# A change to a kernel

A Trainium2 kernel in raw Bass. Each change is traced through the code before it is run; then its result is given, and at the end why.

## The inputs

From the reference program:

~~~python
D_MODEL = 1024
BATCH = 1
SEQ = 256
DEPTH = 1
CTX_LEN = 256
GRID_W = 64
A_HEADS = 4
A_DK = 128
A_DV = 128
A_KW = A_HEADS * A_DK
A_VW = A_HEADS * A_DV
A_CHUNK = 64
B_WIDTH = 512
HYENA_ORDER = 2
HYENA_SHORT = 3
HYENA_EMB = 33
HYENA_BANDS = (HYENA_EMB - 1) // 2
HYENA_FFN = 64
HYENA_FAST_DECAY = 0.3
HYENA_SLOW_DECAY = 1.5
HYENA_TARGET = 1e-2
HYENA_SHIFT = 0.05
HYENA_L1_EPS = 1e-6
D_FF = 2816
N_MOD = 9
RMS_EPS = 1e-6
COL_V = 0
COL_FFW = COL_V + A_VW
COL_FBW = COL_FFW + A_KW
COL_Q = COL_FBW + A_KW
COL_G = COL_Q + A_KW
COL_HY = COL_G + A_VW
COL_MERGE = COL_HY + 3 * B_WIDTH
IN_COLS = COL_MERGE + 2 * D_MODEL
DEPTH_2 = 2
CHUNK = 64
SSD_HEAD_DIM = 64
SSD_WIDTH = D_MODEL // 2
SSD_HEADS = SSD_WIDTH // SSD_HEAD_DIM
SSD_GROUPS = 2
SSD_HPG = SSD_HEADS // SSD_GROUPS
SSD_STATE = 64
SSD_CONV = 4
SSD_XBC = SSD_WIDTH + 2 * SSD_GROUPS * SSD_STATE
RWKV_HEAD_DIM = 64
RWKV_WIDTH = D_MODEL // 4
RWKV_HEADS = RWKV_WIDTH // RWKV_HEAD_DIM
RWKV_DECAY_RANK = 32
def setup_inputs(seed=0):
    out = dict(first_inputs(seed))
    for name, value in second_inputs(seed + 1).items():
        if name != "x":
            out[name + "_2"] = value
    return out
def setup_inputs(seed=0):
    import zlib
    import numpy as np
    out = dict(_drawn_inputs(seed))
    spreads = {}
    factors = {'ctx': 5.38,
     'c_ctx': 4.169,
     'hgrn_lb_logits': 8.0,
     'hyena_conv_b': 4.546,
     'hyena_freq1': 3.112,
     'hyena_freq2': 4.166,
     'ssd_conv_b_2': 4.879,
     'ssd_norm_g_2': 4.275,
     'rwkv_w2_2': 3.471,
     'rwkv_a0_2': 5.182,
     'rwkv_ln_g_2': 8.0,
     'rwkv_ln_b_2': 6.212,
     'gla_b_a_2': 4.635,
     'gla_norm_g_2': 8.0,
     'moe_b_rg_2': 8.0,
     'moe_b_re_2': 5.254}
    for name, (base, spread) in spreads.items():
        noise = np.random.default_rng([zlib.crc32(name.encode()), seed]).standard_normal(out[name].shape)
        drawn = base * np.exp(spread * noise) if base else spread * noise
        out[name] = jnp.asarray(drawn.astype(out[name].dtype))
    for name, factor in factors.items():
        out[name] = (out[name] * factor).astype(out[name].dtype)
    return out
~~~

## The kernel

This version passes the check below. Parts that the changes do not touch are left out, as marked.

~~~python
from contextlib import ExitStack
import math
import numpy as np
import concourse.bass as bass
from concourse import mybir
ALU = mybir.AluOpType
ACT = mybir.ActivationFunctionType
AX = mybir.AxisListType
F32 = mybir.dt.float32
F32R = mybir.dt.float32r
P = 128
T = 256
TT = T // P
D = 1024
DT = D // P
# ... lines 16 to 26 left out
LEVELS = 7
STAGE_SEMAPHORES = 160
# ... lines 29 to 58 left out
class SplitTiles:
    DEPTH = 4
    def __init__(self, ring, first, shapes, high, low, high_ready, low_ready, tile_used):
        self.ring, self.high_part, self.low_part = ring, high, low
        self.high_ready, self.low_ready, self.tile_used = high_ready, low_ready, tile_used
# ... lines 64 to 72 left out
    def upper(self, act, q):
# ... lines 74 to 78 left out
        act.activation(self.parts(q)[0], self.source(q), ACT.Copy).then_inc(self.high_ready, 1)
    def lower(self, dve, q):
        dve.wait_ge(self.high_ready, q + 1)
# ... lines 82 to 96 left out
def semaphores(ctx, nc, names, clear_from=STAGE_SEMAPHORES):
    sems = [ctx.enter_context(nc.semaphore(n, num=STAGE_SEMAPHORES + i)) for i, n in enumerate(names.split())]
    ctx.callback(lambda: nc.all_engine_barrier(
        sems_to_clear=range(clear_from, STAGE_SEMAPHORES + len(sems))))
    return sems
# ... lines 102 to 134 left out
def modulation(nc, t, S, ring, chunks):
    ps, ident = S["ps"], S["ident"]
    H, modv, VA, VB, VC = S["H"], S["modv"], S["VA"], S["VB"], S["VC"]
    with ExitStack() as ctx:
# ... lines 139 to 146 left out
        (ident_in, vec_in, x_in, x_ready, vec_turned, vec_out, silc_zero, c_ready, turned, turned_out, rows_out,
         folded, dve_step, *filter_sems) = semaphores(
            ctx, nc, """ident_in vec_in x_in x_ready vec_turned vec_out silc_zero c_ready turned turned_out
            mod_rows_out mod_folded mod_dve_step """ + " ".join(f"hf_{s}" for s in HyenaFilters.SEMAPHORES.split()))
        block = ctx.enter_context(nc.Block())
        step = Chain(nc.vector, dve_step)
# ... lines 153 to 214 left out
        def _(act):
            act.wait_ge(vec_out, 1)
            act.wait_ge(silc_zero, 1)
            act.activation(silc[:, :, 0:2], VA[:, VA_C:VA_C + 2 * DT].rearrange("p (s k) -> p k s", s=2),
                           ACT.Silu).then_inc(c_ready, 1)
            filters.activations(act)
# ... lines 221 to 247 left out
                w = ring.view(n, DT, CH)
                for k in range(DT):
                    g = k % 4
                    ins = pe.matmul(ps[32 * g:32 * g + 32, 5 + n % 2, :], silc[:, k, :], w[:, k, :],
                                    start=(k < 4), stop=(k >= 4))
                ins.then_inc(ring.used, 1)
                if n:
                    fold_rows(n - 1)
                if 0 <= n - FILTER_FROM < filters.STEPS:
                    filters.products(pe, n - FILTER_FROM)
            fold_rows(17)
def norm_modulate(nc, S, W, part, name, room=None):
    ps, ones, H, modv, NH, NL = S["ps"], S["ones"], S["H"], S["modv"], S["NH"], S["NL"]
    with ExitStack() as ctx:
        rstd = ctx.enter_context(nc.sbuf_tensor(f"{name}_rstd", [P, W], F32))
        N = room if room is not None else ctx.enter_context(nc.sbuf_tensor(f"{name}_n", [P, DT, W], F32))
        squares, summed, mean_ready, root_ready, dve_step, scaled, act_step, high_ready = semaphores(
            ctx, nc, " ".join(f"{name}_{s}" for s in
                              "squares summed mean_ready root_ready dve_step scaled act_step high_ready".split()))
        block = ctx.enter_context(nc.Block())
        @block.scalar
        def _(act):
            for d in range(DT):
                act.activation(N[:, d, 0:W], H[:, d, 0:W], ACT.Square).then_inc(squares, 1)
            act.wait_ge(mean_ready, 1)
            act.activation(rstd[:], rstd[:], ACT.Sqrt).then_inc(root_ready, 1)
            for d in range(DT):
                act.wait_ge(scaled, d + 1)
                for s in range(W // T):
                    v = N[:, d, s * T:(s + 1) * T]
                    ins = act.activation(v, v, ACT.Identity, scale=modv[:, s, (part + 1) * DT + d:(part + 1) * DT + d + 1],
                                         bias=modv[:, s, part * DT + d:part * DT + d + 1])
                ins.then_inc(act_step, 1)
                if d:
                    act.wait_ge(act_step, d)
                    act.activation(NH[:, d - 1, 0:W], N[:, d - 1, 0:W], ACT.Copy).then_inc(high_ready, 1)
            act.wait_ge(act_step, DT)
            act.activation(NH[:, DT - 1, 0:W], N[:, DT - 1, 0:W], ACT.Copy).then_inc(high_ready, 1)
        @block.tensor
        def _(pe):
            for d in range(DT):
                pe.wait_ge(squares, d + 1)
                ins = pe.matmul(ps[:, 0, 0:W], ones[:], N[:, d, 0:W], start=(d == 0), stop=(d == DT - 1))
            ins.then_inc(summed, 1)
        @block.vector
        def _(dve):
            step = Chain(dve, dve_step)
            dve.wait_ge(summed, 1)
            dve.tensor_scalar(rstd[:], ps[:, 0, 0:W], 1.0 / D, RMS_EPS, ALU.mult, ALU.add).then_inc(mean_ready, 1)
            dve.wait_ge(root_ready, 1)
            step(dve.reciprocal(rstd[:], rstd[:]))
            for d in range(DT):
                dve.tensor_tensor(N[:, d, 0:W], H[:, d, 0:W], rstd[:], ALU.mult).then_inc(scaled, 1)
            for d in range(DT):
                dve.wait_ge(high_ready, d + 1)
                dve.tensor_tensor(NL[:, d, 0:W], N[:, d, :], NH[:, d, 0:W].bitcast(F32), ALU.subtract)
def feed_forward(nc, S, ring, chunks, W, part, base, name):
    ps, H, NH, NL, modv = S["ps"], S["H"], S["NH"], S["NL"], S["modv"]
# ... lines 306 to 308 left out
    with ExitStack() as ctx:
        hid = ctx.enter_context(nc.sbuf_tensor(f"{name}_hid", [P, FT, W], F32))
        sg = S["X"][:].rearrange("p a (b n) -> p (a b) n", b=2)[:, :, 0:W]
        hid_high = ctx.enter_context(nc.sbuf_tensor(f"{name}_hid_high", [P, 4, W], F32R))
        hid_low = ctx.enter_context(nc.sbuf_tensor(f"{name}_hid_low", [P, 4, W], F32R))
        high_ready, low_ready, tile_used, silu_ready, hid_ready, hid_high_ready, hid_low_ready = semaphores(
            ctx, nc, " ".join(f"{name}_{s}" for s in """high_ready low_ready tile_used silu_ready hid_ready
            hid_high_ready hid_low_ready""".split()))
        block = ctx.enter_context(nc.Block())
        shapes = [(DT, P * len(tiles_of(g))) for g in range(GROUPS) for _ in range(2)] + [(8, CH), (8, CH), (6, CH)] * 2
        W_ = SplitTiles(ring, base, shapes, S["w_high"], S["w_low"], high_ready, low_ready, tile_used)
        @block.sync
        def _(sp):
            refill(sp, ring, chunks, base, FFN_CHUNKS)
        @block.tensor
        def _(pe):
            for g in range(GROUPS):
                for u in range(2):
                    if g:
                        pe.wait_ge((silu_ready, hid_ready)[u], 4 * g)
                    for k in range(DT):
                        outs = [(ps[:, 4 * u + j, 0:W], NH[:, k, 0:W], NL[:, k, 0:W]) for j in range(len(tiles_of(g)))]
                        W_.products(pe, (2 * g + u) * DT + k, outs, k == 0, k == DT - 1)
            for half in range(2):
                pe.wait_ge((silu_ready, hid_ready)[half], FT)
                for k in range(FT):
                    r = half * FT + k
                    pe.wait_ge(hid_low_ready, r + 1)
                    outs = [(ps[:, 4 * half + d, 0:W], hid_high[:, r % 4, :], hid_low[:, r % 4, :]) for d in range(4)]
                    W_.products(pe, GATED + r, outs, k == 0, k == FT - 1)
        @block.scalar
        def _(act):
            for q in range(len(W_)):
                W_.upper(act, q)
                g, at = divmod(q, 2 * DT)
                if q < GATED and at == DT + 4:
                    act.wait_ge(tile_used, (2 * g + 1) * DT)
                    if g:
                        act.wait_ge(hid_ready, 4 * g)
                    for i in tiles_of(g):
                        act.activation(sg[:, i % 4, :], ps[:, i % 4, 0:W], ACT.Silu).then_inc(silu_ready, 1)
                if q >= GATED:
                    r = q - GATED
                    act.wait_ge(hid_ready, r % FT + 1)
                    act.activation(hid_high[:, r % 4, :], hid[:, r % FT, :], ACT.Copy).then_inc(hid_high_ready, 1)
        @block.vector
        def _(dve):
            def add_output(half):
                dve.wait_ge(tile_used, GATED + (half + 1) * FT)
                for d in range(4):
                    m = 4 * half + d
                    for s in range(W // T):
# ... lines 361 to 363 left out
            for q in range(len(W_)):
# ... lines 365 to 371 left out
                if 0 <= g < GROUPS and at == 4:
                    dve.wait_ge(tile_used, (2 * g + 2) * DT)
                    for i in tiles_of(g):
                        dve.wait_ge(silu_ready, i + 1)
                        dve.tensor_tensor(hid[:, i, :], sg[:, i % 4, :], ps[:, 4 + i % 4, 0:W],
# ... lines 377 to 383 left out
def input_projection(nc, S, ring, chunks):
    ps, NH, NL = S["ps"], S["NH"], S["NL"]
    V, SG, MG, Q, G, HY = S["V"], S["SG"], S["MG"], S["Q"], S["G"], S["HY"]
    with ExitStack() as ctx:
        high_ready, low_ready, tile_used, act_out, dve_out = semaphores(
            ctx, nc, "win_high_ready win_low_ready win_tile_used win_act_out win_dve_out")
        block = ctx.enter_context(nc.Block())
        W_ = SplitTiles(ring, C_WIN, [(DT, CH)] * len(WIN_KINDS), S["w_high"], S["w_low"], high_ready, low_ready, tile_used)
        by_dve = [kind in DVE_KINDS for kind, _ in WIN_KINDS]
        bank = lambda c, j: 4 * (c % 2) + j
        @block.sync
        def _(sp):
            refill(sp, ring, chunks, C_WIN, 12)
        @block.tensor
        def _(pe):
            for c, (kind, _) in enumerate(WIN_KINDS):
                if c >= 2:
                    pe.wait_ge(dve_out if by_dve[c - 2] else act_out, by_dve[:c - 1].count(by_dve[c - 2]))
                W = 2 * T if kind in ("f0", "f1") else T
                for k in range(DT):
                    if kind == "v":
                        outs = [(ps[:, bank(c, j), :], NH[:, k, j * P:(j + 1) * P], NL[:, k, j * P:(j + 1) * P])
                                for j in range(2 * TT)]
                    else:
                        outs = [(ps[:, bank(c, j), 0:W], NH[:, k, 0:W], NL[:, k, 0:W]) for j in range(4)]
                    W_.products(pe, c * DT + k, outs, k == 0, k == DT - 1, tokens_out=(kind == "v"))
# ... lines 410 to 456 left out
def hgrn2(nc, S):
    ps, ident, ones, VA, VB = S["ps"], S["ident"], S["ones"], S["VA"], S["VB"]
    V, SG, Q, G = S["V"], S["SG"], S["Q"], S["G"]
    NL = LEVELS + 1
    with ExitStack() as ctx:
# ... lines 462 to 464 left out
        cum = S["N"][:].rearrange("p (r h) t -> p r h t", r=2)
        keep = sb("keep", [P, T])
        EB = sb("EB", [P, 2, NL, T])
        prod = sb("prod", [P, 2, NL * P])
# ... lines 469 to 475 left out
        (lb_diff, lb_ready, masks_in, f_ready, log_ready, cum_ready, diff_ready, e_ready, ctx_decay, eb_ready, kd_ready,
         q_decay, kd_turned, kdt_ready, s0_made, s0_out, scores, prod_ready, cross_done, o_done, sq_ready,
         summed, mean_ready, root_ready, head_done, act_step, dve_step, pool_step) = semaphores(
            ctx, nc, " ".join(f"hg_{s}" for s in """lb_diff lb_ready masks_in f_ready log_ready cum_ready diff_ready
            e_ready ctx_decay eb_ready kd_ready q_decay kd_turned kdt_ready s0_made s0_out scores prod_ready
            cross_done o_done sq_ready summed mean_ready root_ready head_done act_step dve_step pool_step""".split()))
        block = ctx.enter_context(nc.Block())
        HD = [(h, r) for h in range(HEADS_A) for r in range(2)]
        @block.sync
        def _(sp):
            sp.dma_start(masks[:], S["t"]["c_masks"].rearrange("p (r l c) -> p r l c", r=2, l=NL)).then_inc(masks_in, 16)
        @block.vector
        def _(dve):
            step = Chain(dve, dve_step)
# ... lines 490 to 512 left out
            def merge_kq(x):
                h, r = HD[x]
                dve.wait_ge(e_ready, x + 1)
                for l in range(NL):
                    s = 1 << l
                    e = EB[:, x % 2, l, :].rearrange("p (n two s) -> p n two s", two=2, s=s)
# ... lines 519 to 535 left out
            def mask(x):
                h, r = HD[x]
                for tt in range(TT):
# ... lines 539 to 543 left out
                    dve.tensor_tensor(prod[:, y % 2, :], ps[:, 2 * (y % 2):2 * (y % 2) + 2, :].rearrange("p a b -> p (a b)"),
# ... lines 545 to 549 left out
            def normalise(h):
                dve.wait_ge(summed, h + 1)
                dve.tensor_scalar(rs, ps[:, 7, 0:T], 1.0 / P, RMS_EPS, ALU.mult, ALU.add).then_inc(mean_ready, 1)
                dve.wait_ge(root_ready, h + 1)
# ... lines 554 to 565 left out
        def _(pool):
            pool.wait_ge(cum_ready, 1)
            for x, (h, r) in enumerate(HD):
                if x >= 2:
                    pool.wait_ge(scores, 3 * (x - 1))
                for l in range(NL):
                    ins = block_differences(pool, EB[:, x % 2, l, :], cum[:, r, h, 0:T], 2 << l, r)
                ins.then_inc(diff_ready, 1)
        @block.scalar
        def _(act):
            def norm_act(h):
                act.wait_ge(cross_done, 3 * (2 * h + 2))
                act.activation(sq, ps[:, 5 + h % 2, 0:T], ACT.Square).then_inc(sq_ready, 1)
                act.wait_ge(mean_ready, h + 1)
                act.activation(rs, rs, ACT.Sqrt).then_inc(root_ready, 1)
# ... lines 581 to 586 left out
            for x, (h, r) in enumerate(HD):
                act.wait_ge(diff_ready, x + 1)
                act.activation(EB[:, x % 2], EB[:, x % 2], ACT.Exp).then_inc(e_ready, 1)
# ... lines 590 to 599 left out
        def _(pe):
            def state_part(x):
                h, r = HD[x]
                pe.wait_ge(kd_ready, x + 1)
                if x >= 1:
                    pe.wait_ge(s0_out, 2 * x)
                for s in range(TT):
                    ins = pe.transpose(ps[:, 4, s * P:(s + 1) * P], kd[:, x % 2, s * P:(s + 1) * P], ident[:])
                ins.then_inc(kd_turned, 1)
                pe.wait_ge(kdt_ready, x + 1)
                for s in range(TT):
                    ins = pe.matmul(ps[:, 4, T:T + P], kdt[:, x % 2, s * P:(s + 1) * P],
                                    V[:, TT + s, h * P:(h + 1) * P], start=(s == 0), stop=(s == TT - 1))
                ins.then_inc(s0_made, 1)
            def score_part(x):
                h, r = HD[x]
                pe.wait_ge(eb_ready, x + 1)
                for tt in range(TT):
# ... lines 618 to 621 left out
                    for l in range(NL):
                        a, b = (SG[:, r, h, c], Q[:, h, c]) if l == 0 else (EB[:, x % 2, l - 1, c],) * 2
# ... lines 624 to 628 left out
                pe.matmul(ps[:, 4, T + P:T + 2 * P], EB[:, x % 2, NL - 1, early], EB[:, x % 2, NL - 1, late],
                          start=True, stop=True).then_inc(scores, 1)
            def out_part(x):
# ... lines 632 to 638 left out
                for tt in range(TT):
                    y = 2 * x + tt
                    pe.wait_ge(prod_ready, y + 1)
                    for l in range(NL):
                        ins = pe.matmul(ps[:, bank, tt * P:(tt + 1) * P], V[:, tt, h * P:(h + 1) * P],
                                        prod[:, y % 2, l * P:(l + 1) * P], start=False, stop=False, skip_group_check=True)
                    ins.then_inc(cross_done, 1)
                early, late = (1, 0) if r else (0, 1)
                pe.wait_ge(s0_out, 2 * x + 2)
                pe.matmul(ps[:, bank, late * P:(late + 1) * P], V[:, early, h * P:(h + 1) * P], cross[:, x % 2, :],
                          start=False, stop=(r == 1), skip_group_check=True).then_inc(cross_done, 1)
            def norm_part(h):
                pe.wait_ge(sq_ready, h + 1)
                if h >= 1:
                    pe.wait_ge(mean_ready, h)
                pe.matmul(ps[:, 7, 0:T], ones[:], sq, start=True, stop=True).then_inc(summed, 1)
            pe.wait_ge(masks_in, 16)
            for x in range(8):
                state_part(x)
                score_part(x)
                out_part(x)
                if x % 2 == 1 and x >= 3:
                    norm_part(x // 2 - 1)
            norm_part(3)
TWO_PI_PARTS = (6.28125, 0.0019353071693331003, 2 * math.pi - 6.28125 - 0.0019353071693331003)
ROUND = 1.5 * 2.0 ** 23
PI_INSIDE = 3.1415925
class HyenaFilters:
    SEMAPHORES = "consts lin arg_ready sin_ready taps_lin taps_ready mag_ready mag_read scaled spectrum spectrum_out stored"
    STEPS = 14
    def __init__(self, ctx, nc, S, sems, dve_step):
        sb = lambda n, s: ctx.enter_context(nc.sbuf_tensor(f"hf_{n}", s, F32))
        self.S, self.dve_step = S, dve_step
        (self.consts, self.lin, self.arg_ready, self.sin_ready, self.taps_lin, self.taps_ready, self.mag_ready,
         self.mag_read, self.scaled, self.spectrum, self.spectrum_out, self.stored) = sems
        self.KS = sb("KS", [P, 2, 4, BW])
        self.CF, self.CG, self.window = (sb(n, [P, TT, CH]) for n in ("CF", "CG", "window"))
        self.feat = sb("feat", [33, T])
        self.w1, self.w2, self.w3 = sb("w1", [33, 64]), sb("w2", [64, 64]), sb("w3", [64, 4 * BW])
# ... lines 678 to 687 left out
    def products(self, pe, i):
        ps, hid = self.S["ps"], self.hid
# ... lines 690 to 706 left out
        elif k == 1:
            if o:
                pe.wait_ge(self.scaled, 1)
# ... lines 710 to 713 left out
        else:
            m = k - 2
            pe.wait_ge(self.scaled, o + 1)
# ... lines 717 to 721 left out
    def arithmetic(self, dve, i):
        ps, VC, hk, arg, rnd, rn = self.S["ps"], self.S["VC"], self.hk, self.arg, self.rnd, self.rn
        if i < 2:
            dve.wait_ge(self.lin, i + 1)
            b, fr = VC[:, 2 * i:2 * i + 1], VC[:, 2 * i + 1:2 * i + 2]
            self.dve_step(dve.tensor_scalar(arg[:], ps[0:64, 7, 0:T], b, fr, ALU.add, ALU.mult))
            self.dve_step(dve.tensor_scalar(rnd[:], arg[:], 1.0 / (2 * math.pi), ROUND, ALU.mult, ALU.add))
            self.dve_step(dve.tensor_scalar(rnd[:], rnd[:], ROUND, None, ALU.subtract))
            for part in TWO_PI_PARTS:
                self.dve_step(dve.scalar_tensor_tensor(arg[:], rnd[:], -part, arg[:], ALU.mult, ALU.add))
# ... lines 732 to 740 left out
        elif k == 1:
            dve.wait_ge(self.mag_read, 4 * o + 4)
            self.dve_step(dve.tensor_scalar(rn[:], ps[:, 7, :], HYENA_L1_EPS, None, ALU.add))
            self.dve_step(dve.reciprocal(rn[:], rn[:]))
            dve.wait_ge(self.taps_ready, 4 * o + 4)
            dve.tensor_tensor(hk, hk, rn[:].unsqueeze(1).to_broadcast([P, 4, BW]), ALU.mult).then_inc(self.scaled, 1)
    def activations(self, act):
        ps, KS, hk = self.S["ps"], self.KS, self.hk
# ... lines 749 to 751 left out
        for o in range(2):
# ... lines 753 to 757 left out
            for m in range(4):
                act.wait_ge(self.spectrum, 4 * o + m + 1)
                act.activation(KS[:, o, m, :], ps[:, 1 + m, :], ACT.Copy).then_inc(self.spectrum_out, 1)
            act.wait_ge(self.spectrum_out, 4 * (o + 1))
            act.dma_start(self.S["spectra"][:, o], KS[:, o]).then_inc(self.stored, 16)
def hyena_mix(nc, S):
    ps, ident, VA, VB, HY = S["ps"], S["ident"], S["VA"], S["VB"], S["HY"]
    KS, OB, t = S["SG"][:], S["Q"], S["t"]
    with ExitStack() as ctx:
        sb = lambda n, s: ctx.enter_context(nc.sbuf_tensor(f"hm_{n}", s, F32))
        u3 = S["N"][:].rearrange("p d t -> p (d t)")[:, 0:12 * T].rearrange("p (c t) -> p c t", c=12)
# ... lines 769 to 772 left out
        bases_in, spectra_in, z_ready, turned, zt_ready, spectrum, y_ready, conv_done, dve_step = semaphores(
            ctx, nc, " ".join(f"hm_{s}" for s in "bases_in spectra_in z_ready turned zt_ready spectrum y_ready conv_done dve_step".split()))
        block = ctx.enter_context(nc.Block())
        @block.sync
        def _(sp):
            sp.dma_start(CF[:], t["c_cf"].rearrange("(a p) n -> p a n", p=P)).then_inc(bases_in, 16)
            for o in range(2):
                sp.dma_start(KS[:, o], S["spectra"][:, o]).then_inc(spectra_in, 16)
            sp.dma_start(CI[:], t["c_ci"].rearrange("(a p) n -> p a n", p=P)).then_inc(bases_in, 16)
        @block.vector
        def _(dve):
            step = Chain(dve, dve_step)
# ... lines 785 to 845 left out
def merge_heads(nc, S, ring, chunks):
    ps, H, MG, modv = S["ps"], S["H"], S["MG"], S["modv"]
    OA, OB, Y = S["G"], S["Q"], S["N"]
    with ExitStack() as ctx:
        ta = ctx.enter_context(nc.sbuf_tensor("mh_ta", [P, 2, 2, T], F32))
        pair_ready, ta_done, y_ready, out_ready, h_done, dve_step = semaphores(
            ctx, nc, " ".join(f"mh_{s}" for s in "pair_ready ta_done y_ready out_ready h_done dve_step".split()))
        block = ctx.enter_context(nc.Block())
        @block.sync
        def _(sp):
            refill(sp, ring, chunks, C_PROJ, 4)
# ... lines 857 to 919 left out
def to_tokens(nc, t, S):
    ps, ident, ones, H, VA, X = S["ps"], S["ident"], S["ones"], S["H"], S["VA"], S["X"]
    with ExitStack() as ctx:
        rstd = ctx.enter_context(nc.sbuf_tensor("tk_rstd", [P, T], F32))
        N = ctx.enter_context(nc.sbuf_tensor("tk_n", [P, DT, T], F32))
        squares, summed, mean_ready, root_ready, dve_step, scaled, turned = semaphores(
            ctx, nc, " ".join(f"tk_{s}" for s in "squares summed mean_ready root_ready dve_step scaled turned".split()))
        block = ctx.enter_context(nc.Block())
        @block.scalar
        def _(act):
            for d in range(DT):
                act.activation(N[:, d, 0:T], H[:, d, 0:T], ACT.Square).then_inc(squares, 1)
            act.wait_ge(mean_ready, 1)
            act.activation(rstd[:], rstd[:], ACT.Sqrt).then_inc(root_ready, 1)
        @block.tensor
        def _(pe):
            for d in range(DT):
                pe.wait_ge(squares, d + 1)
                ins = pe.matmul(ps[:, 0, 0:T], ones[:], N[:, d, 0:T], start=(d == 0), stop=(d == DT - 1))
            ins.then_inc(summed, 1)
            for d in range(DT):
                pe.wait_ge(scaled, d + 1)
                for a in range(TT):
                    ins = pe.transpose(ps[:, 2 + 2 * a + d // 4, (d % 4) * P:(d % 4 + 1) * P],
                                       N[:, d, a * P:(a + 1) * P], ident[:])
            ins.then_inc(turned, 1)
        @block.vector
        def _(dve):
            step = Chain(dve, dve_step)
            dve.wait_ge(summed, 1)
            dve.tensor_scalar(rstd[:], ps[:, 0, 0:T], 1.0 / D, RMS_EPS, ALU.mult, ALU.add).then_inc(mean_ready, 1)
            dve.wait_ge(root_ready, 1)
            step(dve.reciprocal(rstd[:], rstd[:]))
            for d in range(DT):
                dve.scalar_tensor_tensor(N[:, d, 0:T], H[:, d, 0:T], VA[:, VA_FNORM + d:VA_FNORM + d + 1], rstd[:],
                                         ALU.mult, ALU.mult).then_inc(scaled, 1)
            dve.wait_ge(turned, 1)
            for a in range(TT):
                dve.tensor_copy(X[:, a, :], ps[:, 2 + 2 * a:4 + 2 * a, :].rearrange("p a n -> p (a n)"))
def residual_norm(nc, S, name, g_row, b_row, add, out=None):
    ps, ident, X, XT = S["ps"], S["ident"], S["X"], S["XT"]
    with ExitStack() as ctx:
# ... lines 962 to 966 left out
        rows_in, var_ready, sd_ready, x_ready, turned, xt_ready, dve_step, stored = sems = semaphores(
            ctx, nc, " ".join(f"{name}_{s}" for s in
                              "rows_in var_ready sd_ready x_ready turned xt_ready dve_step stored".split()))
        with nc.Block() as block:
            @block.sync
            def _(sp):
                sp.dma_start(g[:], g_row.partition_broadcast(P)).then_inc(rows_in, 16)
                sp.dma_start(b[:], b_row.partition_broadcast(P)).then_inc(rows_in, 16)
                sp.wait_ge(rows_in, 32)
                if out is not None:
                    for a in range(TT):
                        sp.wait_ge(x_ready, a + 1)
                        sp.dma_start(out[0, a * P:(a + 1) * P, :], X[:, a, :]).then_inc(stored, 16)
                    sp.wait_ge(stored, 16 * TT)
            @block.vector
            def _(dve):
                step = Chain(dve, dve_step)
# ... lines 984 to 1006 left out
            def _(pe):
                for a in range(TT):
                    pe.wait_ge(x_ready, a + 1)
                    for d in range(DT):
                        ins = pe.transpose(ps[:, 4 + 2 * a + d // 4, (d % 4) * P:(d % 4 + 1) * P],
                                           X[:, a, d * P:(d + 1) * P], ident[:])
                    ins.then_inc(turned, 1)
            @block.scalar
            def _(act):
                act.wait_ge(var_ready, 1)
                act.activation(sd[:], sd[:], ACT.Sqrt).then_inc(sd_ready, 1)
                for a in range(TT):
                    act.wait_ge(turned, a + 1)
                    act.activation(XT[:, :, a * P:(a + 1) * P],
                                   ps[:, 4 + 2 * a:6 + 2 * a, :].rearrange("p a (d t) -> p (a d) t", d=4), ACT.Copy)
# ... lines 1022 to 1024 left out
class SsdMixer:
    SEMAPHORES = """conv_ready silu_ready turned m_ready exp_ready ln_ready adt_ready acs_made acs_out rows_made cb_made
        diff_ready decay_ready sd_ready y_made mean_ready root_ready bm_ready y_taken"""
    def __init__(self, ctx, nc, S, sems, step):
        sb = lambda n, s: ctx.enter_context(nc.sbuf_tensor(f"sd_{n}", s, F32))
        self.S, self.step = S, step
        (self.conv_ready, self.silu_ready, self.turned, self.m_ready, self.exp_ready, self.ln_ready, self.adt_ready,
         self.acs_made, self.acs_out, self.rows_made, self.cb_made, self.diff_ready, self.decay_ready, self.sd_ready,
         self.y_made, self.mean_ready, self.root_ready, self.bm_ready, self.y_taken) = sems
# ... lines 1034 to 1043 left out
        S, step, dt, m = self.S, self.step, self.dt, self.m
# ... lines 1045 to 1073 left out
        dve.tensor_copy(self.acs[:], self.S["ps"][:, 4, 0:16].rearrange("p (a h) -> p a h", a=TT)).then_inc(self.acs_out, 1)
# ... lines 1075 to 1081 left out
        self.step(dve.tensor_copy(self.xh[:], self.S["ps"][:, 4:6, :]))
# ... lines 1083 to 1085 left out
        ps, acs, SD = self.S["ps"], self.acs, self.SD
# ... lines 1087 to 1094 left out
        ps, cbm, triu = self.S["ps"], self.cbm, self.S["triu"]
# ... lines 1096 to 1110 left out
    def take_outputs(self, dve):
        dve.wait_ge(self.y_made, 1)
        dve.tensor_tensor(self.S["YT"][:, :, 0:BW], self.S["ps"][:, 4:6, :], self.xh[:], ALU.add).then_inc(self.y_taken, 1)
    def finish(self, dve):
        YT, RB, rs, sq, step = self.S["YT"], self.S["RB"], self.rs, self.sq, self.step
        y = YT[:, :, 0:BW]
        dve.wait_ge(self.y_taken, 1)
# ... lines 1118 to 1120 left out
        dve.tensor_scalar(rs[:], rs[:], 1.0 / 256, RMS_EPS, ALU.mult, ALU.add).then_inc(self.mean_ready, 1)
        dve.wait_ge(self.root_ready, 1)
# ... lines 1123 to 1139 left out
    def root(self, act):
        act.wait_ge(self.mean_ready, 1)
        act.activation(self.rs[:], self.rs[:], ACT.Sqrt).then_inc(self.root_ready, 1)
    def sum_steps(self, pe):
        ps, triu, ones, adt = self.S["ps"], self.S["triu"], self.S["ones"], self.adt
# ... lines 1145 to 1149 left out
        ps, triu, ones, adtb = self.S["ps"], self.S["triu"], self.S["ones"], self.adtb
# ... lines 1151 to 1165 left out
        ps, bm, xc = self.S["ps"], self.bm, self.xc
# ... lines 1167 to 1173 left out
        ps, SD, xdt = self.S["ps"], self.SD, self.xdt
# ... lines 1175 to 1182 left out
class GlaMixer:
    SEMAPHORES = """gate_made m_ready e_ready ln_ready diff_ready decay_ready km_ready scored prod_ready cross_ready
        o_made mean_ready root_ready"""
    NL = LEVELS + 1
    def __init__(self, ctx, nc, S, sems, step, ssd):
        sb = lambda n, s: ctx.enter_context(nc.sbuf_tensor(f"gl_{n}", s, F32))
        self.S, self.step = S, step
        (self.gate_made, self.m_ready, self.e_ready, self.ln_ready, self.diff_ready, self.decay_ready, self.km_ready,
         self.scored, self.prod_ready, self.cross_ready, self.o_made, self.mean_ready, self.root_ready) = sems
        self.x, self.m, self.e, self.keep = (sb(n, [P, T]) for n in ("x", "m", "e", "keep"))
        self.EB = sb("EB", [P, self.NL, T])
        self.KM = sb("KM", [P, 2, self.NL + 1, T])
        self.prod = ssd.adtb[:].rearrange("p a h t -> p a (h t)")
        self.cross = ssd.xc[:, 0:2, :].rearrange("p a (b t) -> p (a b) t", b=2)
        self.sq = ssd.bm
        self.rs = sb("rs", [P, TT * 4])
    def gate(self, pe):
        pe.matmul(self.S["ps"][:, 3, 0:T], self.S["WA2"][:], self.S["GA"][:], start=True, stop=True).then_inc(self.gate_made, 1)
    def head_products(self, pe, h, cross_free):
        ps, KM, EB, prod, NL = self.S["ps"], self.KM, self.EB, self.prod, self.NL
        pe.wait_ge(self.km_ready, h + 1)
        for tt in range(TT):
            y = 2 * h + tt
            if y >= 2:
                pe.wait_ge(self.prod_ready, y - 1)
            c = slice(tt * P, (tt + 1) * P)
            for l in range(NL):
                ins = pe.matmul(ps[:, 2 * (y % 2) + l // 4, (l % 4) * P:(l % 4 + 1) * P],
                                KM[:, h % 2, l, c], self.S["GQ"][:, c] if l == 0 else EB[:, l - 1, c], start=True, stop=True)
            ins.then_inc(self.scored, 1)
        if h == 0:
            pe.wait_ge(cross_free, 1)
        pe.matmul(ps[:, 4, h * P:(h + 1) * P], KM[:, h % 2, NL, 0:P], EB[:, NL - 1, P:T],
                  start=True, stop=True).then_inc(self.scored, 1)
        out = lambda tt: ps[:, 5, tt * 256 + h * HD64:tt * 256 + (h + 1) * HD64]
        for tt in range(TT):
            y = 2 * h + tt
            pe.wait_ge(self.prod_ready, y + 1)
            v = self.S["GV"][:, tt, h * HD64:(h + 1) * HD64]
            for l in range(NL):
                ins = pe.matmul(out(tt), prod[:, y % 2, l * P:(l + 1) * P], v,
                                start=(l == 0), stop=(l == NL - 1 and tt == 0))
            if tt == 0:
                ins.then_inc(self.o_made, 1)
        pe.wait_ge(self.cross_ready, h + 1)
        pe.matmul(out(1), self.cross[:, h, :], self.S["GV"][:, 0, h * HD64:(h + 1) * HD64],
                  start=False, stop=True).then_inc(self.o_made, 1)
    def activations(self, act):
        act.wait_ge(self.m_ready, 1)
# ... lines 1232 to 1235 left out
        act.activation(self.EB[:], self.EB[:], ACT.Exp).then_inc(self.decay_ready, 1)
    def root(self, act):
        act.wait_ge(self.mean_ready, 1)
        act.activation(self.rs[:], self.rs[:], ACT.Sqrt).then_inc(self.root_ready, 1)
    def gate_argument(self, dve):
        S, x, m, step = self.S, self.x, self.m, self.step
# ... lines 1242 to 1244 left out
        step(dve.tensor_scalar(x[:], S["ps"][:, 3, 0:T], S["VL"][:, VL_GBA:VL_GBA + 1], None, ALU.add))
        step(dve.tensor_scalar(m[:], x[:], -1.0, None, ALU.mult))
        dve.tensor_tensor(m[:], m[:], x[:], ALU.min).then_inc(self.m_ready, 1)
    def differences(self, dve):
# ... lines 1249 to 1253 left out
        for l in range(self.NL):
            ins = block_differences(dve, self.EB[:, l, :], e[:], 2 << l, False)
        ins.then_inc(self.diff_ready, 1)
    def merge_keys_queries(self, dve):
        dve.wait_ge(self.decay_ready, 1)
        for l in range(self.NL):
            v = self.EB[:, l, :].rearrange("p (n two s) -> p n two s", two=2, s=1 << l)
# ... lines 1261 to 1264 left out
    def one_head(self, dve, h):
# ... lines 1266 to 1268 left out
        dve.tensor_scalar(self.KM[:, h % 2, 0, :], self.S["GK"][:], hm4[:, h:h + 1], None, ALU.mult)
        dve.tensor_scalar(self.KM[:, h % 2, 1:, :], self.EB[:], hm4[:, h:h + 1], None, ALU.mult).then_inc(self.km_ready, 1)
    def mask(self, dve, h):
        ps, prod = self.S["ps"], self.prod
        for tt in range(TT):
# ... lines 1274 to 1277 left out
            dve.tensor_tensor(prod[:, y % 2, :], ps[:, 2 * (y % 2):2 * (y % 2) + 2, :].rearrange("p a b -> p (a b)"),
# ... lines 1279 to 1281 left out
    def finish(self, dve):
        S, sq, rs, step = self.S, self.sq, self.rs, self.step
        GG, y = S["GG"], S["YT"][:, :, 768:1024]
        dve.wait_ge(self.o_made, 8)
        step(dve.tensor_copy(y, S["ps"][:, 5, :].rearrange("p (a c) -> p a c", a=TT)))
        step(dve.tensor_tensor(sq[:], y, y, ALU.mult))
        step(dve.tensor_reduce(rs[:], sq[:].rearrange("p a (h c) -> p (a h) c", c=HD64), AX.X, ALU.add))
        dve.tensor_scalar(rs[:], rs[:], 1.0 / HD64, RMS_EPS, ALU.mult, ALU.add).then_inc(self.mean_ready, 1)
        step(dve.tensor_tensor(GG[:], GG[:], S["RB"][:, RB_GLAN:RB_GLAN + 256].unsqueeze(1).to_broadcast([P, TT, 256]), ALU.mult))
        dve.wait_ge(self.root_ready, 1)
# ... lines 1292 to 1296 left out
def project_and_mix(nc, S, ring, l):
    ps, ident, XT, t = S["ps"], S["ident"], S["XT"], S["t"]
    VL, RB, LR, WA2 = S["VL"], S["RB"], S["LR"], S["WA2"]
    with ExitStack() as ctx:
        rows = ctx.enter_context(nc.sbuf_tensor("rows2", [VL_ROWS, P], F32))
        vec_in, vec_turned, vec_out, tile_ready, act_out, dve_out, dve_step, *mixer_sems = semaphores(
            ctx, nc, "w2_vec_in w2_vec_turned w2_vec_out w2_tile_ready w2_act_out w2_dve_out w2_dve_step "
            + " ".join([f"sd_{s}" for s in SsdMixer.SEMAPHORES.split()] + [f"gl_{s}" for s in GlaMixer.SEMAPHORES.split()]))
        step = Chain(nc.vector, dve_step)
        ssd_sems = len(SsdMixer.SEMAPHORES.split())
        ssd = SsdMixer(ctx, nc, S, mixer_sems[:ssd_sems], step)
        gla = GlaMixer(ctx, nc, S, mixer_sems[ssd_sems:], step, ssd)
# ... lines 1309 to 1315 left out
        bank = lambda i: i % 6 if i < OWN else 7 - (i - OWN) % 2
        layer = lambda name: t[name + "_2"][bass.ds(l, 1)]
        with nc.Block() as block:
# ... lines 1319 to 1353 left out
            def _(pe):
                for i, (n, kind, col, w, j, last) in enumerate(flat):
# ... lines 1356 to 1372 left out
                        else:
                            ins = pe.matmul(ps[0:w, bank(i), 0:T], wv[:, k, col:col + w], XT[:, k, :],
                                            start=(k == 0), stop=(k == DT - 1))
                    ins.then_inc(ring.used if last else tile_ready, 1)
                    if i - OWN == 3:
                        ssd.sum_steps(pe)
                    elif i - OWN == 4:
                        ssd.sum_rows(pe)
                    elif i - OWN == 5:
                        ssd.turn(pe)
                    elif i - OWN == 8:
                        ssd.scores(pe)
                        gla.gate(pe)
                    elif i - OWN in (10, 11):
                        ssd.outputs(pe, i - OWN - 10)
                for h in range(4):
                    gla.head_products(pe, h, ssd.y_taken)
            @block.scalar
            def _(act):
                for i, (n, kind, col, w, j, last) in enumerate(flat):
                    if i == OWN:
                        ssd.activations(act)
                    if kind in BY_ACT:
                        ready(act, i)
                        act.activation(dest[kind](j), ps[:, bank(i), 0:w], ACT.Silu).then_inc(act_out, 1)
                ssd.decays(act)
                gla.activations(act)
                ssd.root(act)
                gla.root(act)
            @block.vector
            def _(dve):
                dve.memset(S["XBC"][:, :, 0:3], 0.0)
                dve.memset(S["RW"][:, :, 0:1], 0.0)
                for i, (n, kind, col, w, j, last) in enumerate(flat):
                    if i == OWN:
# ... lines 1408 to 1411 left out
                        ssd.begin(dve)
# ... lines 1413 to 1416 left out
                    if i - OWN in (0, 1, 2):
                        ssd.tap(dve, i - OWN + 1)
                    if i - OWN == 2:
                        ssd.time_steps(dve)
                    elif i - OWN == 4:
                        ssd.running_sums(dve)
                    elif i - OWN == 6:
                        ssd.token_major(dve)
                    elif i - OWN == 7:
                        ssd.differences(dve)
                    elif i - OWN == 9:
                        ssd.weights(dve)
                        gla.gate_argument(dve)
                    elif i - OWN == 10:
                        gla.differences(dve)
                    elif i - OWN == 11:
                        gla.merge_keys_queries(dve)
                        gla.one_head(dve, 0)
                ssd.take_outputs(dve)
                for h in range(4):
                    if h < 3:
                        gla.one_head(dve, h + 1)
                    gla.mask(dve, h)
                    if h == 0:
                        ssd.finish(dve)
                gla.finish(dve)
# ... lines 1443 to 1452 left out
def rwkv_mixer(nc, S):
    ps, ident, blockones = S["ps"], S["ident"], S["blockones"]
    masks, triu, VL, RB, LR, RW, YT, hm2 = S["masks"], S["triu"], S["VL"], S["RB"], S["LR"], S["RW"], S["YT"], S["hm2"]
    with ExitStack() as ctx:
# ... lines 1457 to 1478 left out
        names = """mixed low_ready low_made sig_ready glog_ready cum_ready ssq_ready ssq_made exp_ready root_req root_ready
            ops_ready vt_made vt_ready bonus_made mats_a mats_a_out mats_b mats_b_out mats_d mats_d_out first_ready ct_ready
            x_made x_out tx_made t_ready tok_made tok_out r_made r_out u_made u_out y_made s_made s_out mean_ready
            sd_ready dve_step act_step pool_step""".split()
        sems = semaphores(ctx, nc, " ".join(f"rk_{s}" for s in names))
# ... lines 1484 to 1490 left out
        with nc.Block() as block:
            @block.vector
            def _(dve):
                step = Chain(dve, dve_step := s["dve_step"])
# ... lines 1495 to 1530 left out
                dve.wait_ge(s["root_ready"], 1)
# ... lines 1532 to 1608 left out
                dve.tensor_scalar(mean[:], mean[:], 1.0 / HD64, 64e-5, ALU.mult, ALU.add).then_inc(s["mean_ready"], 1)
# ... lines 1610 to 1623 left out
            def _(act):
# ... lines 1625 to 1640 left out
                act.activation(sq[:], sq[:], ACT.Sqrt).then_inc(s["root_ready"], 1)
                for l in range(2, LEVELS + 1):
                    for c in range(2):
                        act.wait_ge(s["x_made"], 2 * (l - 2) + c + 1)
                        act.activation(X[:, half(c), :], bank8(0)[:, half(c), :], ACT.Copy).then_inc(s["x_out"], 1)
                act.wait_ge(s["mean_ready"], 1)
# ... lines 1647 to 1741 left out
def output_projection(nc, S, ring, l):
    ps, ident, YT, YF, t = S["ps"], S["ident"], S["YT"], S["YF"], S["t"]
    with ExitStack() as ctx:
        turned, yf_ready, used = sems = semaphores(ctx, nc, "op_turned op_yf_ready op_used")
        with nc.Block() as block:
            @block.sync
            def _(sp):
                for j in range(4):
                    load_expert_chunk(sp, S, l, 0, j)
# ... lines 1751 to 1767 left out
            def _(act):
                for a in range(TT):
                    act.wait_ge(turned, a + 1)
                    act.activation(YF[:, :, a * P:(a + 1) * P],
                                   ps[:, 4 + 2 * a:6 + 2 * a, :].rearrange("p a (d t) -> p (a d) t", d=4),
                                   ACT.Copy).then_inc(yf_ready, 1)
        return sems
def route(nc, S, l):
    ps, XT, WR, BR, gates, rank = S["ps"], S["XT"], S["WR"], S["BR"], S["gates"], S["rank"]
    with ExitStack() as ctx:
# ... lines 1778 to 1787 left out
        logits, group_diff, group_exp, pair_diff, pair_exp, chosen_ready, ranked, dve_step = semaphores(
            ctx, nc, "rt_logits rt_group_diff rt_group_exp rt_pair_diff rt_pair_exp rt_chosen_ready rt_ranked rt_dve_step")
        block = ctx.enter_context(nc.Block())
        @block.sync
        def _(sp):
            for j in (4, 5):
                load_expert_chunk(sp, S, l, 0, j)
        @block.tensor
        def _(pe):
            for a in range(TT):
                for k in range(DT):
                    ins = pe.matmul(ps[:, 4, a * 64:a * 64 + 36], XT[:, k, a * P:(a + 1) * P], WR[:, k, :],
                                    start=(k == 0), stop=(k == DT - 1))
            ins.then_inc(logits, 1)
            pe.wait_ge(chosen_ready, 1)
            strict, ones = S["triu_strict"], S["ones"]
            pe.matmul(ps[:, 5, 0:32], strict[:], chosen[:, 0, :], start=True, stop=True)
            pe.matmul(ps[:, 5, 32:64], strict[:], chosen[:, 1, :], start=True, stop=False)
            pe.matmul(ps[:, 5, 32:64], ones[:], chosen[:, 0, :], start=False, stop=True)
            pe.matmul(ps[:, 5, 64:96], ones[:], chosen[:, 0, :], start=True, stop=False)
            pe.matmul(ps[:, 5, 64:96], ones[:], chosen[:, 1, :], start=False, stop=True).then_inc(ranked, 1)
        @block.scalar
        def _(act):
            act.wait_ge(group_diff, 1)
            act.activation(eg[:], eg[:], ACT.Exp).then_inc(group_exp, 1)
            act.wait_ge(pair_diff, 1)
            act.activation(ws[:], ws[:], ACT.Exp).then_inc(pair_exp, 1)
# ... lines 1815 to 1878 left out
def experts(nc, S, l):
    ps, zeros = S["ps"], S["zeros"]
    with ExitStack() as ctx:
        zero_ready, = semaphores(ctx, nc, "ex_zero_ready")
        block = ctx.enter_context(nc.Block())
        @block.vector
        def _(dve):
            dve.memset(zeros[:], 0.0).then_inc(zero_ready, 1)
        @block.tensor
        def _(pe):
            pe.wait_ge(zero_ready, 1)
            for b in range(4):
                pe.matmul(ps[:, b, :], zeros[:, 0:P], zeros[:], start=True, stop=False, skip_group_check=True)
# ... lines 1892 to 1908 left out
def expert_round(nc, S, l, first):
    ps, ident, X, gates, rank, iota = (S[n] for n in ("ps", "ident", "X", "gates", "rank", "iota"))
    xc = S["XT"]
    ye = S["YT"]
    with ExitStack() as ctx:
# ... lines 1914 to 1920 left out
        (used, sel_ready, selg_ready, gathered, xc_low_ready, xc_high_ready, gt_turned, gt_ready, silu_ready, h_ready,
         turned, ht_ready, ye_low_ready, ye_high_ready, dve_step) = semaphores(
# ... lines 1923 to 1926 left out
        block = ctx.enter_context(nc.Block())
# ... lines 1928 to 1930 left out
        def _(sp):
            for j in range(CPB):
                if j >= NS:
                    sp.wait_ge(used, j - NS + 1)
                if j >= NS or not first:
                    load_expert_chunk(sp, S, l, 0, j)
            with sp.Fori(1, NB) as i:
                for j in range(CPB):
                    sp.wait_ge(used, CPB * i + (j - NS + 1))
                    load_expert_chunk(sp, S, l, i, j)
# ... lines 1941 to 2019 left out
        def _(act):
            with act.Fori(0, NB) as i:
                act.wait_ge(gathered, 2 * i + 1)
                act.activation(xc[:, 0:4, :], bank_pair(4), ACT.Copy).then_inc(xc_low_ready, 1)
                for p in range(PAIRS):
                    act.wait_ge(gt_turned, PAIRS * i + p + 1)
                    act.activation(GT[:, p, :], ps[:, 6, 0:T], ACT.Copy).then_inc(gt_ready, 1)
                    act.wait_ge(used, CPB * i + (6 * p + 2))
                    act.activation(sg[:], ps[:, 4, :], ACT.Silu).then_inc(silu_ready, 1)
                    act.wait_ge(turned, PAIRS * i + p + 1)
                    act.activation(hT[:], ps[:, 4, :].rearrange("p (f t) -> p f t", f=4), ACT.Copy).then_inc(ht_ready, 1)
                    act.wait_ge(used, CPB * i + (6 * p + 6))
                    act.activation(ye[:, p, 0:CH], ps[:, 6, :], ACT.Copy).then_inc(ye_low_ready, 1)
# ... lines 2033 to 2061 left out
def program(nc, t, out):
    t = dict(t)
    with ExitStack() as ctx:
        sb = lambda n, s, c=ctx: c.enter_context(nc.sbuf_tensor(n, s, F32))
        S = {"t": t, "ps": ctx.enter_context(nc.psum_tensor("ps", [P, 8, 512], F32))}
# ... lines 2067 to 2071 left out
        with ExitStack() as two:
            second_block(nc, t, S, Ring(two, nc, "ring2", buf), two, lambda n, s: sb(n, s, two),
                         lambda n, s: two.enter_context(nc.sbuf_tensor(n, s, mybir.dt.int32)))
        with ExitStack() as last:
            (stored,) = semaphores(last, nc, "stored")
            block = last.enter_context(nc.Block())
            @block.sync
            def _(sp):
                sp.dma_start(out[0].rearrange("(a p) d -> p a d", p=P), S["X"][:]).then_inc(stored, 16)
                sp.wait_ge(stored, 16)
def first_block(nc, t, S, ring, sb):
    for name, shape in (("H", [P, DT, 2 * T]), ("modv", [P, 2, N_MOD * DT]), ("VA", [P, VA_ROWS]),
                        ("VB", [P, VB_ROWS]), ("VC", [64, 4])):
        S[name] = sb(name, shape)
    chunks = first_block_chunks(t)
    S["spectra"] = nc.dram_tensor("spectra", (P, 2, 4, BW), F32).ap()
    with ExitStack() as ctx:
        (set_ones,) = semaphores(ctx, nc, "set_ones")
        block = ctx.enter_context(nc.Block())
        @block.gpsimd
        def _(pool):
            pool.memset(S["ones"][:], 1.0).then_inc(set_ones, 1)
    modulation(nc, t, S, ring, chunks)
    def split_norm(c, W, part, name, room=None):
# ... lines 2096 to 2103 left out
    with ExitStack() as mix:
# ... lines 2105 to 2110 left out
        S["N"] = mix.enter_context(nc.sbuf_tensor("N", [P, DT, 2 * T], F32))
# ... lines 2112 to 2119 left out
def second_block(nc, t, S, ring, two, sb, sb_int):
# ... lines 2121 to 2125 left out
        S[name] = sb(name, shape)
# ... lines 2127 to 2129 left out
        S[name] = S["arena"][:, at:at + n].rearrange("p (a b) -> p a b", a=shape[0])
# ... lines 2131 to 2136 left out
    with ExitStack() as ctx:
        const_in, lr_zero = semaphores(ctx, nc, "const_in lr_zero")
        block = ctx.enter_context(nc.Block())
        @block.sync
        def _(sp):
            for name in ("triu", "triu_strict", "blockones", "hm2", "hm4", "iota"):
                sp.dma_start(S[name][:], t["c_" + name]).then_inc(const_in, 16)
            sp.wait_ge(const_in, 96)
        @block.gpsimd
        def _(pool):
            pool.memset(S["LR"][:], 0.0).then_inc(lr_zero, 1)
# ... lines 2148 to 2216 left out
~~~

## The check

Each version is built for the chip and then run in the instruction-level simulator with its race detector on. The run must end, and the outputs must be finite and agree with the reference within bounds. A version can fail by a data race, a semaphore race, a deadlock, NaN or inf, wrong values, a read of memory that it has not written, or a refusal by the build. The simulator fills memory that was never written with NaN and refuses most reads of bytes that still belong to an earlier tile. The race detector takes semaphore waits and drains, with what follows from them, as order. Queue order serves between TensorE's matmuls and transposes, except in the row-tile case below; on another engine it does not order a compute instruction's write after an earlier compute instruction's read, whatever the distance. It also counts as data races, when nothing orders them, two engines on one PSUM bank and 32-partition quadrant, reads included; two matmuls from different row tiles of one tiling mode into one bank and quadrant; and two Pool instructions in which different Q7 cores both read or both write the same 16 partitions, the cores being counted from each operand's start partition. A wait on an engine's compute instruction covers its earlier compute instructions. Most reads of SBUF or PSUM bytes last written under another tensor's name are refused, padding included.

## Change 1, to the kernel above

~~~diff
--- before.py
+++ after.py
@@ -653,12 +653,15 @@
                     pe.wait_ge(mean_ready, h)
                 pe.matmul(ps[:, 7, 0:T], ones[:], sq, start=True, stop=True).then_inc(summed, 1)
             pe.wait_ge(masks_in, 16)
+            state_part(0)
+            score_part(0)
             for x in range(8):
-                state_part(x)
-                score_part(x)
-                out_part(x)
                 if x % 2 == 1 and x >= 3:
                     norm_part(x // 2 - 1)
+                if x < 7:
+                    state_part(x + 1)
+                    score_part(x + 1)
+                out_part(x)
             norm_part(3)
 TWO_PI_PARTS = (6.28125, 0.0019353071693331003, 2 * math.pi - 6.28125 - 0.0019353071693331003)
 ROUND = 1.5 * 2.0 ** 23
@@ -1198,8 +1201,8 @@
         self.rs = sb("rs", [P, TT * 4])
     def gate(self, pe):
         pe.matmul(self.S["ps"][:, 3, 0:T], self.S["WA2"][:], self.S["GA"][:], start=True, stop=True).then_inc(self.gate_made, 1)
-    def head_products(self, pe, h, cross_free):
-        ps, KM, EB, prod, NL = self.S["ps"], self.KM, self.EB, self.prod, self.NL
+    def head_scores(self, pe, h, cross_free):
+        ps, KM, EB, NL = self.S["ps"], self.KM, self.EB, self.NL
         pe.wait_ge(self.km_ready, h + 1)
         for tt in range(TT):
             y = 2 * h + tt
@@ -1214,6 +1217,8 @@
             pe.wait_ge(cross_free, 1)
         pe.matmul(ps[:, 4, h * P:(h + 1) * P], KM[:, h % 2, NL, 0:P], EB[:, NL - 1, P:T],
                   start=True, stop=True).then_inc(self.scored, 1)
+    def head_output(self, pe, h):
+        ps, prod, NL = self.S["ps"], self.prod, self.NL
         out = lambda tt: ps[:, 5, tt * 256 + h * HD64:tt * 256 + (h + 1) * HD64]
         for tt in range(TT):
             y = 2 * h + tt
@@ -1385,8 +1390,11 @@
                         gla.gate(pe)
                     elif i - OWN in (10, 11):
                         ssd.outputs(pe, i - OWN - 10)
+                gla.head_scores(pe, 0, ssd.y_taken)
                 for h in range(4):
-                    gla.head_products(pe, h, ssd.y_taken)
+                    if h < 3:
+                        gla.head_scores(pe, h + 1, ssd.y_taken)
+                    gla.head_output(pe, h)
             @block.scalar
             def _(act):
                 for i, (n, kind, col, w, j, last) in enumerate(flat):
~~~

### Trace

**Step 1. The diff, hunk by hunk.**
- Hunk 1 (`hgrn2`, TensorE loop): `state_part(x + 1)` and `score_part(x + 1)` now come before `out_part(x)`, and `norm_part` moves to the head of the trip. It touches `ps` banks 0 to 7, `prod` slots `y % 2`, `cross`, and the semaphores `scores`, `prod_ready`, `cross_done`, `s0_out`, `sq_ready`, `summed`.
- Hunk 2: `head_products` is renamed `head_scores`, and `prod` is dropped from its names.
- Hunk 3: the output half becomes `head_output(pe, h)`. It touches bank 5, `prod`, `cross`, `prod_ready`, `cross_ready`, `o_made`.
- Hunk 4: the caller issues `head_scores(h + 1)` before `head_output(h)`. It touches banks 0 to 4, `km_ready`, `scored`, `prod_ready`.

**Step 2. The new TensorE order in `hgrn2`.**
With S for `state_part`, C for `score_part`, O for `out_part` and N for `norm_part`:
- Old: S0 C0 O0 S1 C1 O1 S2 C2 O2 S3 C3 O3 N0 S4 C4 O4 S5 C5 O5 N1 … S7 C7 O7 N2 N3.
- New: S0 C0 | S1 C1 O0 | S2 C2 O1 | S3 C3 O2 | N0 S4 C4 O3 | S5 C5 O4 | N1 S6 C6 O5 | S7 C7 O6 | N2 O7 | N3.

Every part is issued once. Each C adds 3 to `scores` (matching `3 * (x - 1)` in the pool wait), and each O adds 3 to `cross_done`. The totals are unchanged and only the interleaving differs. A `wait_ge` holds the TensorE queue, so everything a part waits for must be producible without parts issued later.

**Step 3. Can N(h) be met in its new place?**
`norm_part` begins with `pe.wait_ge(sq_ready, h + 1)`. `norm_act(h)` raises it after `act.wait_ge(cross_done, 3 * (2 * h + 2))`.
- N0 needs `cross_done` = 6, from O0 and O1. It stands after O2, where the count is 9.
- N1 needs 12 and stands after O4 (15).
- N2 needs 18 and stands after O6 (21).
- N3 needs 24 and stands after O7 (24).

The counts on TensorE's side suffice. In the old order N0 followed S3 C3, and it still does, so only O3 has moved behind it. Where ScalarE calls `norm_act` lies in lines 590 to 599, which are left out.

**Step 4. Does C(x + 1) need O(x)?**
The scores for step y go to the bank pair `2 * (y % 2)`, which `mask(x)` reads into `prod[:, y % 2, :]`. O(x) reads `prod[:, y % 2, …]` for y = 2x and 2x + 1. C1 (y = 2, 3) rewrites banks 0 to 3, so `mask(0)` must have read them, and `mask(0)` needs only C0. C2 (y = 4) needs `mask(1)` at y = 2 to be done. `mask(1)` overwrites `prod` slot 0, whose reader is O0, and O0 precedes S2 C2 in the new order. At the last trip, C7 needs `mask(6)`, which needs O5, and O5 is issued before S7. Through `prod` alone the dataflow has no cycle.

The waits inside `score_part` (618 to 621, 624 to 628), inside `mask` (539 to 543) and the VectorE call order are left out.

**Step 5. S(x + 1) before O(x): `s0_out` and bank 4.**
S1 waits `s0_out >= 2`, and O0 waits `s0_out >= 2 * 0 + 2 = 2`, the same value. In general S(x + 1) waits for 2x + 2, which the old order already reached before the end of O(x). The two increments per x come from copies out of bank 4, one of the state at `T:T + P` and one of the cross scores at `T + P:T + 2 * P`. S(x + 1) therefore still writes bank 4 only after both copies of trip x.

Those copies fill `cross[:, x % 2, :]`. The copy for trip 1 goes to slot 1 while O0 reads slot 0. The copy for trip 2 goes to slot 0, follows C2, and C2 follows O0 on TensorE. The Trainium skill's page "TensorE: Matmul & The Clock Gate" states that matmuls start and finish in program order, so a wait on C2's `scores` increment covers O0's read of slot 0. The producers of `s0_out` are in lines 519 to 535 and 545 to 549, which are left out.

**Step 6. Can S(x + 1) get `kd_ready` and C(x + 1) get `eb_ready` before O(x)?**
Both come from VectorE after `e_ready`, which follows `diff_ready`. The pool waits `scores >= 3 * (x - 1)`: x = 2 needs C0, and x = 7 needs 18, reached by C5. None of this chain names `cross_done` in the printed lines. A cycle could arise if VectorE sat in `mask(x + 1)` or `normalise` ahead of `merge_kq`, and that order (554 to 565) is not printed. Hunk 1 stays open on this point.

**Step 7. GLA: the new order and its waits.**
- TensorE: C0 | C1 O0 | C2 O1 | C3 O2 | O3.
- VectorE, as printed: `one_head(0)`, `take_outputs`, `one_head(1)`, `mask(0)`, `ssd.finish`, `one_head(2)`, `mask(1)`, `one_head(3)`, `mask(2)`, `mask(3)`, `gla.finish`.

The trips run as follows:
- C1 waits `km_ready >= 2`, given by `one_head(1)`, then `prod_ready >= 1` and `>= 2` (y = 2, 3), given by `mask(0)`, which needs only C0.
- O0 waits `prod_ready` 1 and 2, then `cross_ready >= 1`.
- C2 waits `km_ready >= 3`. `one_head(2)` rewrites `KM` slot 0, last read by C0. C2 then waits `prod_ready` 3 and 4 from `mask(1)`, which needs C1 and O0, both issued earlier.
- C3 needs `mask(2)`, which needs O1, and O1 precedes C3.

No cycle arises here. `o_made` ends at 8, two per head, as `finish` expects.

**Step 8. GLA: who keeps `mask(h + 1)` off `prod` while O(h) reads it?**
`mask(1)` at y = 2 writes `prod[:, 0, :]`, and O0 reads `prod[:, 0, l * P:(l + 1) * P]`. In the old order C1 followed O0, so the wait for C1's `scored` increment covered O0's reads. In the new order C1 precedes O0, and that cover is gone.

An explicit wait is the other possible cover. `finish` needs only a final count, yet `o_made` is raised once after tt = 0 (`if tt == 0: ins.then_inc(self.o_made, 1)`) and once after tt = 1. That gives one count per `prod` slot released. `cross_done` in `hgrn2` has the same form, `ins.then_inc(cross_done, 1)` per tt. The per-slot increments have no printed consumer, and lines 1274 to 1277 hold four lines ahead of the `prod` write. The printed shape points to a slot-release wait, though the line itself is left out.

**Step 9. GLA: banks 4 and 5.**
C(h + 1) writes `ps[:, 4, (h + 1) * P:(h + 2) * P]`, new columns of the bank that VectorE reads for the cross of head h (1279 to 1281, left out). The Trainium skill's page "PSUM — Partial Sum Buffer" states that two engines on one bank and quadrant collide even at disjoint columns.

In the old order O0's `pe.wait_ge(self.cross_ready, h + 1)` stood between the read of head 0's cross and C1's bank 4 matmul. In the new order C1's bank 4 matmul is preceded only by `km_ready >= 2` and `prod_ready >= 2`, and the `cross_free` wait applies to h = 0 alone. The cross read stands after the `prod` writes in `mask`, since lines 1280 and 1281 follow the `tt` loop, so `prod_ready >= 2` covers the instruction before it and not the read. On the VectorE side, a wait for head 0's scores reaches 3 at most, and C1's bank 4 matmul raises 6. TensorE's write of bank 4 for head 1 and VectorE's read of bank 4 for head 0 are unordered, and the same holds for heads 2 and 3.

Bank 5 accumulation is unaffected, because no score matmul writes bank 5.

**Step 10. Weighing.**
No deadlock follows from the printed lines, although Step 6 leaves one possible in `hgrn2`, which runs first. The Step 9 conflict holds on every schedule, because the `cross_ready` wait that ordered bank 4 now comes after the next write to it. Step 8 may add a second race on `prod`. The forecast is a data race on PSUM bank 4 in the GLA mixer, unless `hgrn2` hangs earlier.

Verdict before the run: it fails with a data race (chance of passing: 5 in 100).

### Result

The version failed with a data race.

~~~text
PsumBankConflict: PSUM bank conflict (core 0): PE WRITE(ps) and the earlier DVE READ(ps) both use PSUM bank 4, partitions 0-31, and nothing orders them: the earlier instruction is DVE instruction #1155 and engine PE is only synchronized with DVE instructions through #1154.
Prior Instruction I-10783 : DVE TensorCopy wait:S[gl_scored]>=3 out=[dt.float32@sd_xc_set:[[1536, 128], [1, 128]]] in=[dt.float32@ps_set+2048:[[4096, 128], [1, 128]]]  update:S[gl_cross_ready]++1
Current Instruction I-10443 :  PE Matmult out=[dt.float32@ps_set+2176:[[4096, 128], [1, 128]]] in=[dt.float32@gl_EB_set+1920:[[2048, 128], [1, 128]], dt.float32@gl_KM_set+4352:[[4608, 128], [1, 128]]] start_tensor_calc=True stop_tensor_calc=True tile_size=(128, 128) tile_position=(0, 0)  update:S[gl_scored]++1
  Fi
~~~

## Trying a fix

Step 9 found this. VectorE's `TensorCopy` of head 0's cross, `gl_scored` >= 3, reads bank 4 while head 1's `Matmult` writes it at offset 2176. A repair can put the `cross_ready` wait before that matmul in `head_scores`, for heads 1, 2 and 3 alike.

~~~diff
--- before.py
+++ after.py
@@ -1216,4 +1216,6 @@
         if h == 0:
             pe.wait_ge(cross_free, 1)
+        else:
+            pe.wait_ge(self.cross_ready, h)
         pe.matmul(ps[:, 4, h * P:(h + 1) * P], KM[:, h % 2, NL, 0:P], EB[:, NL - 1, P:T],
                   start=True, stop=True).then_inc(self.scored, 1)
~~~

Head h now writes bank 4 only after `cross_ready` has reached h, so after VectorE's copy for head h - 1. That copy needs only parts already issued: `head_scores(h - 1)` and, for a `prod` slot, `head_output(h - 2)`. No cycle follows and no count changes. The remaining risk is `prod`, where the left-out lines of `mask` likely wait on `o_made`; if they do not, a data race appears next. A pass is likely. Chance of passing: 86 in 100.

The patched version passed the check.

The run confirms that one wait cures the fault and that both reordered loops pass together; neither hunk was tested alone, and the patched version was not run on a chip. The `prod` risk, a guess at left-out lines, did not appear. Heads 1 to 3's cross matmuls, and the outputs queued behind them, no longer overlap the previous head's cross copy. The level scores still go ahead of the previous output.

## Why change 1 failed

The rule comes from the message, and the Trainium skill's page "PSUM — Partial Sum Buffer" agrees: two engines on one bank and quadrant need a semaphore between them, even at disjoint columns. Before the change, head h's own `cross_ready` wait stood in its output part, ahead of head h + 1's cross matmul. By that page, a chip raises `PSUM_COLLISION` when two such accesses overlap in time, and the reader can get wrong data.

The trace in hindsight. Step 9 decided it: it named the bank, the displaced wait and the counts 3 and 6. It placed the cross read after the `prod` writes by inference from left-out lines; the message confirms the wait of 3 and a copy one instruction past TensorE's last order.

Steps 4 to 6 rested on left-out waits. Step 5 also wrote that both copies of a trip fill `cross[:, x % 2, :]`. That slice feeds an output of P columns, so it has room for one of the two P-column blocks only; where the state copy goes is left out. The failing run reached the GLA mixer, so the `hgrn2` hang left open in Steps 6 and 10 did not occur. Step 8 guessed at a slot-release wait for `prod`. The patched version keeps the new order and passed, so VectorE's writes are ordered after the earlier reads of those slots. The new wait does not supply that order; a wait on `o_made` in the left-out lines of `mask` likely does.

To carry over. When a loop is software-pipelined by moving the next trip's matmuls ahead of this trip's tail, list each wait in the tail that the moved matmuls now precede. Check whether it was the only order between another engine's PSUM read and a write to the same bank and quadrant, disjoint columns included.
